# Final down-projection weight reuse, the look-ahead logic for weight splitting, input row-square placement, and flushing around table preloads

A Trainium2 kernel in Tile, reviewed for correctness before it was run.

## The reference

~~~python
import jax, jax.numpy as jnp
from jax import lax
import numpy as np
D_MODEL = 2048
BATCH = 1
SEQ = 256
DEPTH = 1
N_HEADS = 16
HEAD_DIM = D_MODEL // N_HEADS
ATTN_WIDTH = N_HEADS * HEAD_DIM
CONV_WIDTH = D_MODEL
CONV_KERNEL = 3
MOBA_BLOCK = 256
MOBA_TOPK = 3
Q_CHUNK = 16
D_FF = ((8 * D_MODEL // 3 + 255) // 256) * 256
RMS_EPS = 1e-6
IN_WIDTH = 3 * ATTN_WIDTH + 3 * CONV_WIDTH + 2 * D_MODEL
kernel_name = 'macaron_hybrid_moba_shortconv_alibi'
def rms_norm(x, g):
    xf = x.astype(jnp.float32)
    y = xf * lax.rsqrt(jnp.mean(xf * xf, axis=-1, keepdims=True) + RMS_EPS)
    return (y * g.astype(jnp.float32)).astype(x.dtype)
def swiglu(h, w_gate, w_up, w_down):
    return (jax.nn.silu(h @ w_gate) * (h @ w_up)) @ w_down
def alibi_slopes():
    return jnp.exp2(-8.0 * jnp.arange(1, N_HEADS + 1, dtype=jnp.float32) / N_HEADS)
def moba_attention(q, k, v):
    bsz, s, h, hd = q.shape
    nb = -(-s // MOBA_BLOCK)
    s_pad = nb * MOBA_BLOCK
    pad = ((0, 0), (0, s_pad - s), (0, 0), (0, 0))
    q, k, v = [jnp.pad(a, pad).transpose(0, 2, 1, 3) for a in (q, k, v)]
    kb = k.reshape(bsz, h, nb, MOBA_BLOCK, hd)
    vb = v.reshape(bsz, h, nb, MOBA_BLOCK, hd)
    slopes = alibi_slopes()
    scale = HEAD_DIM ** -0.5
    kmean = jnp.mean(kb.astype(jnp.float32), axis=3)
    gate = jnp.einsum('bhqd,bhnd->bhqn', q.astype(jnp.float32), kmean)
    qblk = jnp.arange(s_pad) // MOBA_BLOCK
    past = jnp.arange(nb)[None, :] < qblk[:, None]
    gate = jnp.where(past, gate, -jnp.inf)
    n_sel = min(MOBA_TOPK, nb)
    _, sel = lax.top_k(gate, n_sel)
    n_chunks = s_pad // Q_CHUNK
    q_chunks = jnp.moveaxis(q.reshape(bsz, h, n_chunks, Q_CHUNK, hd), 2, 0)
    sel_chunks = jnp.moveaxis(sel.reshape(bsz, h, n_chunks, Q_CHUNK, n_sel), 2, 0)
    starts = jnp.arange(n_chunks, dtype=jnp.int32) * Q_CHUNK
    bi = jnp.arange(bsz)[:, None, None, None]
    hi = jnp.arange(h)[None, :, None, None]
    offs = jnp.arange(MOBA_BLOCK)
    def one_chunk(args):
        qc, selc, start = args
        tq = start + jnp.arange(Q_CHUNK)
        own = start // MOBA_BLOCK
        kg = kb[bi, hi, selc]
        vg = vb[bi, hi, selc]
        ko = lax.dynamic_index_in_dim(kb, own, axis=2, keepdims=False)
        vo = lax.dynamic_index_in_dim(vb, own, axis=2, keepdims=False)
        kpos_sel = selc[..., None] * MOBA_BLOCK + offs
        dist_sel = (tq[:, None, None] - kpos_sel).astype(jnp.float32)
        s_sel = jnp.einsum('bhqd,bhqnjd->bhqnj', qc, kg,
                           preferred_element_type=jnp.float32) * scale
        s_sel = s_sel - slopes[:, None, None, None] * dist_sel
        s_sel = jnp.where((selc < own)[..., None], s_sel, -jnp.inf)
        kpos_own = own * MOBA_BLOCK + offs
        dist_own = (tq[:, None] - kpos_own[None, :]).astype(jnp.float32)
        s_own = jnp.einsum('bhqd,bhjd->bhqj', qc, ko,
                           preferred_element_type=jnp.float32) * scale
        s_own = s_own - slopes[:, None, None] * dist_own
        s_own = jnp.where(dist_own >= 0, s_own, -jnp.inf)
        scores = jnp.concatenate(
            [s_sel.reshape(bsz, h, Q_CHUNK, n_sel * MOBA_BLOCK), s_own], axis=-1)
        p = jax.nn.softmax(scores, axis=-1).astype(vg.dtype)
        p_sel = p[..., :n_sel * MOBA_BLOCK].reshape(bsz, h, Q_CHUNK, n_sel, MOBA_BLOCK)
        p_own = p[..., n_sel * MOBA_BLOCK:]
        return (jnp.einsum('bhqnj,bhqnjd->bhqd', p_sel, vg)
                + jnp.einsum('bhqj,bhjd->bhqd', p_own, vo))
    out = lax.map(one_chunk, (q_chunks, sel_chunks, starts))
    out = jnp.moveaxis(out, 0, 2).reshape(bsz, h, s_pad, hd)
    out = out.transpose(0, 2, 1, 3)[:, :s]
    return out.reshape(bsz, s, h * hd)
def short_conv(u, conv_w):
    rhs = conv_w[:, None, :]
    return lax.conv_general_dilated(
        u, rhs, window_strides=(1,), padding=[(CONV_KERNEL - 1, 0)],
        dimension_numbers=('NWC', 'WIO', 'NWC'), feature_group_count=u.shape[-1])
def hybrid_mixer(h, w_in, b_gate, conv_w, w_attn_out, w_conv_out, w_out):
    bsz, s, _ = h.shape
    z = h @ w_in
    cuts = np.cumsum([ATTN_WIDTH] * 3 + [CONV_WIDTH] * 3).tolist()
    q, k, v, gb, gc, xt, g_logits = jnp.split(z, cuts, axis=-1)
    g_logits = (g_logits + b_gate).astype(jnp.float32)
    g_attn = jax.nn.sigmoid(g_logits[..., :D_MODEL]).astype(h.dtype)
    g_conv = jax.nn.sigmoid(g_logits[..., D_MODEL:]).astype(h.dtype)
    shp = (bsz, s, N_HEADS, HEAD_DIM)
    y_attn = moba_attention(q.reshape(shp), k.reshape(shp), v.reshape(shp)) @ w_attn_out
    y_conv = (gb * short_conv(gc * xt, conv_w)) @ w_conv_out
    return (g_attn * y_attn + g_conv * y_conv) @ w_out
def setup_inputs(seed: int = 0) -> dict:
    key = jax.random.key(seed)
    ks = jax.random.split(key, 20)
    def nrm(k, shape, fan_in):
        return jax.random.normal(k, shape, jnp.float32) * (fan_in ** -0.5)
    def gain(k):
        return 1.0 + 0.01 * jax.random.normal(k, (DEPTH, D_MODEL), jnp.float32)
    return {
        'x': jax.random.normal(ks[0], (BATCH, SEQ, D_MODEL), jnp.float32),
        'ffn1_norm': gain(ks[1]),
        'ffn1_w_gate': nrm(ks[2], (DEPTH, D_MODEL, D_FF), D_MODEL),
        'ffn1_w_up': nrm(ks[3], (DEPTH, D_MODEL, D_FF), D_MODEL),
        'ffn1_w_down': nrm(ks[4], (DEPTH, D_FF, D_MODEL), D_FF),
        'mix_norm': gain(ks[5]),
        'w_in': nrm(ks[6], (DEPTH, D_MODEL, IN_WIDTH), D_MODEL),
        'b_gate': 0.01 * jax.random.normal(ks[7], (DEPTH, 2 * D_MODEL), jnp.float32),
        'conv_w': nrm(ks[8], (DEPTH, CONV_KERNEL, CONV_WIDTH), CONV_KERNEL),
        'w_attn_out': nrm(ks[9], (DEPTH, ATTN_WIDTH, D_MODEL), ATTN_WIDTH),
        'w_conv_out': nrm(ks[10], (DEPTH, CONV_WIDTH, D_MODEL), CONV_WIDTH),
        'w_out': nrm(ks[11], (DEPTH, D_MODEL, D_MODEL), D_MODEL),
        'ffn2_norm': gain(ks[12]),
        'ffn2_w_gate': nrm(ks[13], (DEPTH, D_MODEL, D_FF), D_MODEL),
        'ffn2_w_up': nrm(ks[14], (DEPTH, D_MODEL, D_FF), D_MODEL),
        'ffn2_w_down': nrm(ks[15], (DEPTH, D_FF, D_MODEL), D_FF),
        'final_norm': 1.0 + 0.01 * jax.random.normal(ks[16], (D_MODEL,), jnp.float32),
    }
def reference(x, ffn1_norm, ffn1_w_gate, ffn1_w_up, ffn1_w_down, mix_norm, w_in, b_gate,
              conv_w, w_attn_out, w_conv_out, w_out, ffn2_norm, ffn2_w_gate, ffn2_w_up,
              ffn2_w_down, final_norm):
    for l in range(DEPTH):
        x = x + 0.5 * swiglu(rms_norm(x, ffn1_norm[l]), ffn1_w_gate[l], ffn1_w_up[l], ffn1_w_down[l])
        x = x + hybrid_mixer(rms_norm(x, mix_norm[l]), w_in[l], b_gate[l], conv_w[l],
                             w_attn_out[l], w_conv_out[l], w_out[l])
        x = x + 0.5 * swiglu(rms_norm(x, ffn2_norm[l]), ffn2_w_gate[l], ffn2_w_up[l], ffn2_w_down[l])
    return rms_norm(x, final_norm)
_drawn_inputs = setup_inputs
def setup_inputs(seed=0):
    import zlib
    import numpy as np
    out = dict(_drawn_inputs(seed))
    spreads = {}
    factors = {'ffn1_norm': 8.0,
     'mix_norm': 17.389,
     'b_gate': 37.207,
     'ffn2_norm': 200.0,
     'final_norm': 196.115,
     'w_attn_out': 8.0}
    for name, (base, spread) in spreads.items():
        noise = np.random.default_rng([zlib.crc32(name.encode()), seed]).standard_normal(out[name].shape)
        drawn = base * np.exp(spread * noise) if base else spread * noise
        out[name] = __import__('jax').numpy.asarray(drawn.astype(out[name].dtype))
    for name, factor in factors.items():
        out[name] = (out[name] * factor).astype(out[name].dtype)
    return out
~~~

## The kernel before

This version passed the check below.

~~~python
from contextlib import ExitStack
import concourse.bass as bass
import concourse.tile as tile
from concourse import mybir
from concourse.masks import make_identity
from concourse._compat import with_exitstack
F32 = mybir.dt.float32
F32R = mybir.dt.float32r
AF = mybir.ActivationFunctionType
ALU = mybir.AluOpType
AX = mybir.AxisListType
P = 128
D = 2048
T = 256
FF = 5632
H = 16
ND = D // P
NF = FF // P
EPS = 1e-6
CK = 8
CW = CK * P
ROUNDS = ((0, 12), (12, 28), (28, 44))
NW = 4 * P
NB = D // NW
GK = 4
WARM = 6
RING = 17
LOAD_AHEAD = 6
SPLIT_AHEAD = 4
NEG = -3.0e38
G1, GM, G2, BG, CV = 0, 16, 32, 48, 80
NCST = 128
LINE = 32
SHIFT = 24
class Step:
    def __init__(self, chunks, pe, post=None, hold=None, shift=SHIFT):
        self.hold = hold
        self.shift = shift
        self.chunks = chunks
        self.pe = pe
        self.post = post
@with_exitstack
def macaron_kernel(ctx: ExitStack, tc: tile.TileContext, xT, xt, gf, cst, wg1, wu1, wd1, win, wv, wao,
                   wco, wo, wg2, wu2, wd2, out):
    nc = tc.nc
    pool = lambda name, bufs, **kw: ctx.enter_context(tc.tile_pool(name=name, bufs=bufs, **kw))
    const = pool("const", 1)
    wpool = pool("wpool", 5)
    hpool = pool("hpool", 4)
    lpool = pool("lpool", 4)
    work = pool("work", 2)
    pbig = pool("pbig", 5, space=bass.MemoryType.PSUM)
    patt = pool("patt", 1, space=bass.MemoryType.PSUM)
    ctx.enter_context(tc.manual_schedule())
    phase = {}
    def open_ring():
        phase["ctx"] = ExitStack()
        p = phase["ctx"].enter_context(tc.tile_pool(name="rpool", bufs=1))
        phase["ring"] = p.tile([P, RING, 2 * T], F32R, name="ring")
    def open_att():
        phase["ctx"] = ExitStack()
        phase["att"] = phase["ctx"].enter_context(tc.tile_pool(name="apool", bufs=2))
    def ring(k):
        return phase["ring"][:, k, :]
    const.tile([P, 3 * LINE], F32, name="pad")
    x = const.tile([P, 2, D], F32, name="x")
    xn = const.tile([P, ND, 2 * T], F32R, name="xn")
    at = const.tile([P, ND, 2 * T], F32R, name="at")
    sacc = const.tile([P, ND, T], F32, name="sacc")
    xin = sacc
    yout = sacc.rearrange("p a b -> p (a b)").rearrange("p (a b) -> p a b", b=D)
    cs = const.tile([P, NCST], F32, name="cs")
    ident = const.tile([P, P], F32, name="ident")
    dist = const.tile([P, 3 * P], F32, name="dist")
    work.tile([P, LINE + 120], F32, name="padw", tag="padw", bufs=1)
    def vec(off, i):
        return cs[:, off + i:off + i + 1]
    def f32(ap):
        return ap.bitcast(F32)
    def split_col(dst, src, gain=None):
        if gain is None:
            nc.scalar.copy(dst[:, 0:T], src)
            nc.vector.tensor_sub(dst[:, T:2 * T], src, f32(dst[:, 0:T]))
        else:
            nc.scalar.activation(dst[:, 0:T], src, AF.Copy, scale=gain)
            nc.vector.scalar_tensor_tensor(dst[:, T:2 * T], src, gain, f32(dst[:, 0:T]),
                                           op0=ALU.mult, op1=ALU.subtract)
    def psum_big(name):
        return pbig.tile([P, 2 * T], F32, name=name, tag="pbig")
    def tmp(name, n=T):
        t = work.tile([P, T + 8], F32, name=name, tag="tmp", bufs=8)
        return t[:, 0:n]
    R, rcol = {}, {}
    ssq = {}
    def row_square(tag, i, nb, junk):
        if tag not in ssq:
            ssq[tag] = work.tile([P, 2, NB], F32, name="ssq", tag="ssq", bufs=2)
        nc.scalar.activation(junk, x[:, i, nb * NW:(nb + 1) * NW], AF.Square,
                             accum_out=ssq[tag][:, i, nb:nb + 1])
    def row_square_in(i):
        if "f1" not in ssq:
            ssq["f1"] = work.tile([P, 2, NB], F32, name="ssq", tag="ssq", bufs=2)
        for nb in range(NB):
            nc.scalar.activation(at[:, i, :], x[:, i, nb * NW:(nb + 1) * NW], AF.Square,
                                 accum_out=ssq["f1"][:, i, nb:nb + 1])
    def norm_cols(tag, i0=0, i1=2):
        n = i1 - i0
        r = work.tile([P, 8], F32, name="rc", tag="rc", bufs=3)
        v, s, y = r[:, 0:n], r[:, 2:2 + n], r[:, 4:4 + n]
        nc.vector.reduce_sum(s, ssq[tag][:, i0:i1, :], axis=AX.X)
        nc.vector.tensor_scalar(v, s, 1.0 / D, EPS, op0=ALU.mult, op1=ALU.add)
        nc.scalar.activation(s, v, AF.Sqrt)
        nc.vector.reciprocal(y, s)
        nc.vector.tensor_mul(s, v, y)
        nc.vector.tensor_mul(s, s, y)
        nc.vector.tensor_scalar(s, s, -0.5, 1.5, op0=ALU.mult, op1=ALU.add)
        nc.vector.tensor_mul(r[:, 6:6 + n], y, s)
        rcol[tag] = r[:, 6:6 + n]
    def norm_row(tag):
        ps = patt.tile([P, 4 * P], F32, name="psT", tag="psT")
        for i in range(2):
            nc.tensor.matmul(ps[:, i * P:(i + 1) * P], rcol[tag][:, i:i + 1].to_broadcast([P, P]), ident,
                             start=True, stop=True)
        return ps
    def rows(tag):
        ps = norm_row(tag)
        R[tag] = work.tile([P, T], F32, name="R", tag="R", bufs=1)
        nc.vector.tensor_copy(R[tag], ps[:, 0:T])
    def job(name, chunks, rhs, post, hooks={}):
        n = sum(c[1] for c in chunks)
        def pe(parts):
            ps = psum_big("ps")
            k = 0
            for n_done, (hi, lo, nk) in enumerate(parts):
                for j in range(nk):
                    r = rhs(k)
                    nc.tensor.matmul(ps, hi[:, j * P:(j + 1) * P], r, start=(k == 0), stop=False)
                    nc.tensor.matmul(ps[:, 0:T], lo[:, j * P:(j + 1) * P], r[:, 0:T], start=False,
                                     stop=(k == n - 1))
                    k += 1
                hooks.get(n_done, lambda: None)()
                yield
            job_ps[name] = ps
        return Step(chunks, pe, lambda: post(job_ps.pop(name)))
    job_ps = {}
    def merged(ps, scale=None):
        c = tmp("c")
        nc.scalar.copy(c, ps[:, T:2 * T])
        t = tmp("t")
        nc.vector.tensor_add(t, ps[:, 0:T], c)
        return t
    def pieces(w, m, ck=CK):
        return [(w[m][:, k * P:(k + ck) * P], ck) for k in range(0, ND, ck)]
    def wide(w, nb, k0=0, k1=ND):
        return [(w[nb][:, k * NW:(k + 2) * NW], CK) for k in range(k0, k1, 2)]
    def wide_job(chunks, src, post, tiles=(0, 1)):
        n = 2 * len(chunks)
        held = []
        def pe(parts):
            pv = {i: psum_big("pv") for i in tiles}
            held.append(pv)
            k = 0
            for hi, lo, _ in parts:
                for j in range(2):
                    cols = slice(j * NW, (j + 1) * NW)
                    a = src(k)
                    for i in tiles:
                        xh = a[:, i * P:(i + 1) * P]
                        xl = a[:, T + i * P:T + (i + 1) * P]
                        nc.tensor.matmul(pv[i], xh, hi[:, cols], start=(k == 0), stop=False)
                        nc.tensor.matmul(pv[i], xh, lo[:, cols], start=False, stop=False)
                        nc.tensor.matmul(pv[i], xl, hi[:, cols], start=False, stop=(k == n - 1))
                    k += 1
                yield
        return Step(chunks, pe, [lambda q=q: q(held[0]) for q in post], shift=0)
    def turn(m, gain):
        tag = ("psT", "psV")[m % 2]
        ps = patt.tile([P, 4 * P], F32, name=tag, tag=tag)
        for i in range(2):
            nc.tensor.transpose(ps[:, i * P:(i + 1) * P], x[:, i, m * P:(m + 1) * P], ident)
        split_col(xn[:, m, :], ps[:, 0:T], vec(gain, m))
    def residual(nb, factor, tag, gain):
        cols = slice(nb * NW, (nb + 1) * NW)
        def add(pv):
            for i, acc in pv.items():
                if factor is None:
                    nc.vector.tensor_add(x[:, i, cols], acc, x[:, i, cols])
                else:
                    nc.vector.scalar_tensor_tensor(x[:, i, cols], acc, factor, x[:, i, cols],
                                                   op0=ALU.mult, op1=ALU.add)
                if tag is not None:
                    row_square(tag, i, nb, acc)
                if tag == "fin":
                    nc.vector.tensor_mul(yout[:, i, cols], x[:, i, cols], grow[nb])
                    if nb == NB - 1:
                        finish(i)
        if tag is None or tag == "fin":
            return [add]
        return [add, lambda _: None] + [lambda _, m=m: turn(m, gain) for m in range(4 * nb, 4 * nb + 4)]
    def finish(i):
        norm_cols("fin", i, i + 1)
        r = rcol["fin"]
        cuts = (0, 6, 11, 16) if i == 0 else (0, 4, 8, 12, 16)
        for q, (a, b) in enumerate(zip(cuts, cuts[1:])):
            cols = slice(a * P, b * P)
            if q % 2 == 0:
                nc.vector.tensor_scalar(yout[:, i, cols], yout[:, i, cols], r, None, op0=ALU.mult)
            else:
                nc.scalar.activation(yout[:, i, cols], yout[:, i, cols], AF.Copy, scale=r)
            nc.sync.dma_start(out[:, i, cols], yout[:, i, cols])
    grow = {}
    def load_gain(nb):
        grow[nb] = work.tile([P, NW], F32, name="grow", tag="grow", bufs=1)
        nc.sync.dma_start(grow[nb], gf[:, nb * NW:(nb + 1) * NW])
    steps = []
    def switch(opener):
        def pe(_):
            phase["ctx"].close()
            opener()
        steps.append(Step([], pe))
    def side_block(block, rhs, hooks):
        chunks = [(w[:, k * P:(k + GK) * P], GK) for k in range(0, ND, GK) for w, _ in block]
        ps = []
        def pe(parts):
            ps.extend(psum_big("ps") for _ in block)
            for n, (hi, lo, _) in enumerate(parts):
                k0, b = n // len(block) * GK, n % len(block)
                for j in range(GK):
                    k = k0 + j
                    r = rhs(k)
                    nc.tensor.matmul(ps[b], hi[:, j * P:(j + 1) * P], r, start=(k == 0), stop=False)
                    nc.tensor.matmul(ps[b][:, 0:T], lo[:, j * P:(j + 1) * P], r[:, 0:T], start=False,
                                     stop=(k == ND - 1))
                for h in hooks.get(n, ()):
                    h()
                yield
        return Step(chunks, pe, [lambda p=b[1], n=n: p(ps[n]) for n, b in enumerate(block)])
    def seam_hooks(tag):
        return {5: [lambda: norm_cols(tag)], 8: [lambda: rows(tag)]}
    def prepare(k0, k1):
        for k in range(k0, k1):
            split_col(xn[:, k, :], xin[:, k, :], vec(G1, k))
    def ffn(tag, wg, wu, wd, gain_next, next_tag, first=False):
        gates = {}
        block = []
        def gu(t):
            def post_g(ps):
                g = merged(ps)
                nc.vector.tensor_mul(g, g, R[tag][:, 0:T])
                s = tmp("silu")
                nc.scalar.activation(s, g, AF.Silu)
                gates[t] = s
            def post_u(ps):
                u = merged(ps)
                nc.vector.tensor_mul(u, u, R[tag][:, 0:T])
                hh = tmp("hh")
                nc.vector.tensor_mul(hh, u, gates.pop(t))
                split_col(ring(t % RING), hh)
            rhs = lambda k: xn[:, k, :]
            for which, w, post in (("g", wg, post_g), ("u", wu, post_u)):
                if len(block) < (4 if first else 3):
                    block.append((w[t], post))
                    if first and len(block) == 4:
                        hooks = {n: [lambda k=n + 4: prepare(k, k + 4)] for n in (0, 4, 8)}
                        hooks[1] = [lambda: fetch(0)]
                        hooks[5] = [lambda: fetch(1)]
                        hooks[12] = [lambda: row_square_in(0)]
                        steps.append(Step([], lambda _: None, hold=True))
                        steps.append(side_block(block, rhs, hooks))
                    elif not first and len(block) == 3:
                        steps.append(side_block(block, rhs, seam_hooks(tag)))
                    continue
                late = {}
                if first and (which, t) == ("g", 2):
                    late = {0: lambda: (row_square_in(1), norm_cols(tag)), 1: lambda: (rows(tag), release())}
                steps.append(job((tag, which, t), pieces(w, t), rhs, post, late))
        t = 0
        for r, (k0, k1) in enumerate(ROUNDS):
            while t < min(k1 + 1, NF):
                gu(t)
                t += 1
            last = r == len(ROUNDS) - 1
            for nb in range(NB):
                if last and nb == 1:
                    steps.append(Step([], lambda _: nc.scalar.preload_act_table(AF.Sqrt)))
                if last and next_tag == "fin":
                    steps.append(Step([], lambda _, nb=nb: load_gain(nb), hold=False))
                split_last = last and next_tag == "fin" and nb == NB - 1
                for tiles in ((0,), (1,)) if split_last else ((0, 1),):
                    steps.append(wide_job(wide(wd, nb, k0, k1), lambda k, k0=k0: ring((k0 + k) % RING),
                                          residual(nb, 0.5, next_tag if last else None, gain_next), tiles))
    def mixer(gain_next, next_tag):
        rhs = lambda k: xn[:, k, :]
        def scaled(ps):
            t = merged(ps)
            o = tmp("sc")
            nc.vector.tensor_mul(o, t, R["mix"][:, 0:T])
            return o
        held = {}
        block = []
        def win_job(part, c, post):
            if len(block) < 3:
                block.append((win[part * ND + c], post))
                if len(block) == 3:
                    steps.append(side_block(block, rhs, seam_hooks("mix")))
                return
            steps.append(job(("win", part, c), pieces(win, part * ND + c), rhs, post))
        for c in range(ND):
            def post_c(ps):
                held["C"] = scaled(ps)
            def post_x(ps):
                xx = scaled(ps)
                u = tmp("u", T + 2)
                nc.vector.memset(u[:, 0:2], 0.0)
                nc.vector.tensor_mul(u[:, 2:T + 2], held.pop("C"), xx)
                held["u"] = u
            def post_b(ps, c=c):
                b = scaled(ps)
                u = held.pop("u")
                y = tmp("cy")
                w = lambda j: vec(CV, 3 * c + j)
                nc.vector.tensor_scalar(y, u[:, 0:T], w(0), None, op0=ALU.mult)
                nc.vector.scalar_tensor_tensor(y, u[:, 1:T + 1], w(1), y, op0=ALU.mult, op1=ALU.add)
                nc.vector.scalar_tensor_tensor(y, u[:, 2:T + 2], w(2), y, op0=ALU.mult, op1=ALU.add)
                nc.vector.tensor_mul(y, y, b)
                split_col(ring(c), y)
            win_job(4, c, post_c)
            win_job(5, c, post_x)
            win_job(3, c, post_b)
        sig = {}
        def gate_job(part, m):
            def post(ps):
                t = scaled(ps)
                s = work.tile([P, T], F32, name="sig", tag="sig", bufs=4)
                nc.scalar.activation(s, t, AF.Sigmoid, bias=vec(BG, (part - 6) * ND + m))
                sig[part, m] = s
            win_job(part, m, post)
        def conv_out(m):
            def post(ps):
                t = merged(ps)
                nc.vector.tensor_mul(sacc[:, m, :], t, sig.pop((7, m)))
            steps.append(job(("co", m), pieces(wco, m), lambda k: ring(k), post))
        def attn_out(m):
            def post(ps):
                t = merged(ps)
                nc.vector.tensor_mul(t, t, sig.pop((6, m)))
                s = tmp("ss")
                nc.vector.tensor_add(s, t, sacc[:, m, :])
                split_col(ring(m), s)
            steps.append(job(("ao", m), pieces(wao, m), lambda k: at[:, k, :], post))
        gate_job(7, 0)
        gate_job(7, 1)
        for m in range(ND):
            conv_out(m)
            if m + 2 < ND:
                gate_job(7, m + 2)
        vt, qk = {}, {}
        def v_step(g):
            chunks = [(wv[g][:, j * CW:(j + 1) * CW], CK) for j in range(ND * 4 // CK)]
            def pe(parts):
                pv = [psum_big("pv0"), psum_big("pv1")]
                k = 0
                for hi, lo, _ in parts:
                    for j in range(CK // 4):
                        cols = slice(j * 4 * P, (j + 1) * 4 * P)
                        for i in range(2):
                            xh = xn[:, k, i * P:(i + 1) * P]
                            xl = xn[:, k, T + i * P:T + (i + 1) * P]
                            nc.tensor.matmul(pv[i], xh, hi[:, cols], start=(k == 0), stop=False)
                            nc.tensor.matmul(pv[i], xh, lo[:, cols], start=False, stop=False)
                            nc.tensor.matmul(pv[i], xl, hi[:, cols], start=False, stop=(k == ND - 1))
                        k += 1
                    yield
                vt[g] = pv
            def post():
                pv = vt[g]
                v = phase["att"].tile([P, 2, 4 * P], F32, name="v", tag="v")
                for i in range(2):
                    nc.scalar.activation(v[:, i, :], pv[i], AF.Copy, scale=rcol["mix"][:, i:i + 1])
                vt[g] = v
            return Step(chunks, pe, post, shift=0)
        scale = float(H) ** 0.0 * float(P) ** -0.5
        att = {}
        def stage_qk(h):
            def pe(_):
                q, k = qk.pop((0, h)), qk.pop((1, h))
                ps = patt.tile([P, 4 * P], F32, name="psS", tag="psS")
                nc.tensor.matmul(ps[:, 0:P], q[:, 0:P], k[:, 0:P], start=True, stop=True)
                nc.tensor.matmul(ps[:, P:3 * P], q[:, P:2 * P], k, start=True, stop=True)
                s = phase["att"].tile([P, 3 * P], F32, name="s", tag="s")
                slope = 2.0 ** (-8.0 * (h + 1) / H)
                nc.vector.scalar_tensor_tensor(s, dist, slope, ps[:, 0:3 * P], op0=ALU.mult, op1=ALU.add)
                nm = phase["att"].tile([P, 8], F32, name="nm", tag="nm")
                p = phase["att"].tile([P, 3 * P], F32, name="p", tag="p")
                for i, sl in ((0, slice(0, P)), (1, slice(P, 3 * P))):
                    nc.vector.reduce_max(nm[:, i:i + 1], s[:, sl], axis=AX.X, negate=True)
                for i, sl in ((0, slice(0, P)), (1, slice(P, 3 * P))):
                    nc.scalar.activation(p[:, sl], s[:, sl], AF.Exp, bias=nm[:, i:i + 1],
                                         accum_out=nm[:, 2 + i:3 + i])
                nc.vector.reciprocal(nm[:, 4:6], nm[:, 2:4])
                for i, sl in ((0, slice(0, P)), (1, slice(P, 3 * P))):
                    nc.vector.tensor_scalar(p[:, sl], p[:, sl], nm[:, 4 + i:5 + i], None, op0=ALU.mult)
                att[h] = p
            return Step([], pe)
        def stage_t(h):
            def pe(_):
                p = att.pop(h)
                ps = patt.tile([P, 4 * P], F32, name="psT", tag="psT")
                for i in range(3):
                    nc.tensor.transpose(ps[:, i * P:(i + 1) * P], p[:, i * P:(i + 1) * P], ident)
                pt = phase["att"].tile([P, 3 * P], F32, name="pt", tag="pt")
                nc.scalar.copy(pt, ps[:, 0:3 * P])
                att[h] = pt
            return Step([], pe)
        def stage_pv(h):
            def pe(_):
                pt = att.pop(h)
                v = vt[h // 4]
                j = h % 4
                ps = patt.tile([P, 4 * P], F32, name="psV", tag="psV")
                nc.tensor.matmul(ps[:, 0:T], v[:, 0, j * P:(j + 1) * P], pt[:, 0:T], start=True, stop=False)
                nc.tensor.matmul(ps[:, P:T], v[:, 1, j * P:(j + 1) * P], pt[:, T:3 * P], start=False, stop=True)
                split_col(at[:, h, :], ps[:, 0:T])
            return Step([], pe)
        def qk_job(which, h):
            def post(ps):
                t = merged(ps)
                o = phase["att"].tile([P, T], F32, name="qk", tag="qk", bufs=4)
                if which == 0:
                    nc.vector.scalar_tensor_tensor(o, t, scale, R["mix"][:, 0:T], op0=ALU.mult, op1=ALU.mult)
                else:
                    nc.vector.tensor_mul(o, t, R["mix"][:, 0:T])
                qk[which, h] = o
            win_job(which, h, post)
        later = []
        def drain():
            for entry in list(later):
                entry[0] -= 1
                if entry[0] <= 0:
                    steps.append(entry[1])
                    later.remove(entry)
        def after(h):
            later.extend([[2, stage_qk(h)], [3, stage_t(h)], [4, stage_pv(h)]])
        switch(open_att)
        for g in range(4):
            steps.append(v_step(g))
            drain()
            for h in range(4 * g, 4 * g + 4):
                qk_job(0, h)
                drain()
                qk_job(1, h)
                after(h)
                drain()
        for m in range(3):
            gate_job(6, m)
            drain()
        assert not later
        switch(open_ring)
        for m in range(ND):
            attn_out(m)
            if m + 3 < ND:
                gate_job(6, m + 3)
        for nb in range(NB):
            if nb == 1:
                steps.append(Step([], lambda _: nc.scalar.preload_act_table(AF.Sqrt)))
            steps.append(wide_job(wide(wo, nb), ring, residual(nb, None, next_tag, gain_next)))
    ffn("f1", wg1, wu1, wd1, GM, "mix", first=True)
    mixer(G2, "f2")
    ffn("f2", wg2, wu2, wd2, None, "fin")
    chunks = [c + (s.shift,) for s in steps for c in s.chunks]
    raw, split = [], []
    def load(n):
        while len(raw) < min(n, len(chunks)):
            src, nk, _ = chunks[len(raw)]
            w = wpool.tile([P, CW], F32, name="w", tag="w")
            nc.sync.dma_start(w[:, 0:nk * P], src)
            raw.append(w)
    def cut(n):
        while len(split) < min(n, len(chunks)):
            _, nk, off = chunks[len(split)]
            w = raw[len(split)][:, 0:nk * P]
            hi = hpool.tile([P, CW + 4 * LINE], F32R, name="hi", tag="hi")[:, off:off + nk * P]
            lo = lpool.tile([P, CW + 4 * LINE], F32R, name="lo", tag="lo")[:, off:off + nk * P]
            nc.scalar.copy(hi, w)
            nc.vector.tensor_sub(lo, w, f32(hi))
            split.append((hi, lo, nk))
    def fetch(i):
        nc.scalar.dma_start(x[:, i, :], xt[:, i, :])
    open_ring()
    nc.scalar.dma_start(xin[:, 0:2, :], xT[:, 0:2, :])
    nc.sync.dma_start(cs[:, 0:NCST], cst)
    load(1)
    nc.scalar.dma_start(xin[:, 2:4, :], xT[:, 2:4, :])
    load(3)
    nc.scalar.dma_start(xin[:, 4:8, :], xT[:, 4:8, :])
    load(5)
    nc.scalar.preload_act_table(AF.Sqrt)
    nc.vector.memset(x[:, 0, 0:T], 0.0)
    warm = patt.tile([P, 4 * P], F32, name="psS", tag="psS")
    for _ in range(WARM):
        nc.tensor.matmul(warm[:, 0:T], x[:, 0, 0:P], x[:, 0, 0:T], start=True, stop=True)
    make_identity(nc, ident)
    for q0, sl in ((0, slice(0, P)), (P, slice(P, 3 * P))):
        n = sl.stop - sl.start
        nc.gpsimd.iota(dist[:, sl], pattern=[[1, n]], base=-q0, channel_multiplier=-1,
                       allow_small_or_imprecise_dtypes=True)
        nc.gpsimd.affine_select(dist[:, sl], dist[:, sl], pattern=[[-1, n]], compare_op=ALU.is_ge,
                                fill=NEG, base=q0, channel_multiplier=1)
    prepare(0, 2)
    cut(1)
    prepare(2, 4)
    nc.scalar.dma_start(xin[:, 8:12, :], xT[:, 8:12, :])
    nc.scalar.dma_start(xin[:, 12:16, :], xT[:, 12:16, :])
    done = 0
    holding = False
    pending = []
    def release():
        nonlocal holding
        holding = False
    def flush(n=None):
        while pending and not holding and n != 0:
            pending.pop(0)()
            n = None if n is None else n - 1
    for s in steps:
        n = len(s.chunks)
        if s.hold is not None:
            holding = s.hold
        if not n:
            if s.hold is None:
                flush()
            s.pe(None)
            continue
        def parts(n=n):
            nonlocal done
            for _ in range(n):
                load(done + LOAD_AHEAD + 1)
                cut(done + SPLIT_AHEAD)
                yield split[done]
                done += 1
        gen = s.pe(parts())
        for _ in gen:
            flush(1)
        pending.extend(s.post if isinstance(s.post, list) else [s.post])
    flush()
    phase["ctx"].close()
_INS = ["xT", "xt", "gf", "cst", "wg1", "wu1", "wd1", "win", "wv", "wao", "wco", "wo", "wg2", "wu2", "wd2"]
def kernel(x, ffn1_norm, ffn1_w_gate, ffn1_w_up, ffn1_w_down, mix_norm, w_in, b_gate, conv_w, w_attn_out,
           w_conv_out, w_out, ffn2_norm, ffn2_w_gate, ffn2_w_up, ffn2_w_down, final_norm):
    import numpy as np
    import concourse.bacc as bacc
    from concourse.bass_utils import run_bass_kernel_spmd
    def cols(v):
        return np.asarray(v).reshape(-1, P).T
    def tiles(w):
        w = np.asarray(w).reshape(w.shape[-2:])
        k, n = w.shape
        return np.ascontiguousarray(w.reshape(k // P, P, n // P, P).transpose(2, 1, 0, 3)).reshape(n // P, P, k)
    def blocks(w):
        w = np.asarray(w).reshape(w.shape[-2:])
        k, n = w.shape
        w = w.reshape(k // P, P, n // NW, NW).transpose(2, 1, 0, 3)
        return np.ascontiguousarray(w).reshape(n // NW, P, k // P * NW)
    arrays = {
        "xT": np.ascontiguousarray(np.asarray(x)[0].T.reshape(ND, P, T).transpose(1, 0, 2)),
        "xt": np.ascontiguousarray(np.asarray(x)[0].reshape(2, P, D).transpose(1, 0, 2)),
        "gf": np.ascontiguousarray(np.broadcast_to(np.asarray(final_norm).reshape(1, D), (P, D))),
        "cst": np.ascontiguousarray(np.concatenate(
            [cols(ffn1_norm), cols(mix_norm), cols(ffn2_norm), cols(b_gate),
             np.asarray(conv_w)[0].reshape(3, ND, P).transpose(2, 1, 0).reshape(P, 3 * ND)], axis=1)),
        "wg1": tiles(ffn1_w_gate), "wu1": tiles(ffn1_w_up), "wd1": blocks(ffn1_w_down),
        "win": tiles(w_in), "wv": blocks(np.asarray(w_in)[0][:, 2 * D:3 * D]),
        "wao": tiles(w_attn_out), "wco": tiles(w_conv_out), "wo": blocks(w_out),
        "wg2": tiles(ffn2_w_gate), "wu2": tiles(ffn2_w_up), "wd2": blocks(ffn2_w_down),
    }
    nc = bacc.Bacc("TRN2", target_bir_lowering=False, num_devices=1)
    args = [nc.dram_tensor(f"in_{n}", arrays[n].shape, F32, kind="ExternalInput").ap() for n in _INS]
    args.append(nc.dram_tensor("out_y", (P, 2, D), F32, kind="ExternalOutput").ap())
    with tile.TileContext(nc) as tc:
        macaron_kernel(tc, *args)
    r = run_bass_kernel_spmd(nc, [{f"in_{n}": arrays[n] for n in _INS}], core_ids=[0])
    y = r.results[0]["out_y"]
    return np.ascontiguousarray(y.transpose(1, 0, 2)).reshape(1, T, D)
~~~

## The change

The last down-projection block used to stream its weights twice, once per token tile. The new `last_job` streams them once, keeps all eight hi/lo pairs on chip (four in the idle `at` buffer, four in the pools) and runs the second token tile from the kept copies, while the first tile's finish overlaps it. `advance` replaces the fixed look-ahead so that chunks with a home in `at` do not count against the four pool slots. The input row squares become one 2048-wide activation per tile, issued earlier, and the Sqrt preload steps no longer force a full flush of pending post-work.

~~~diff
--- before.py
+++ after.py
@@ -99,11 +99,11 @@
                              accum_out=ssq[tag][:, i, nb:nb + 1])
     def row_square_in(i):
         if "f1" not in ssq:
             ssq["f1"] = work.tile([P, 2, NB], F32, name="ssq", tag="ssq", bufs=2)
-        for nb in range(NB):
-            nc.scalar.activation(at[:, i, :], x[:, i, nb * NW:(nb + 1) * NW], AF.Square,
-                                 accum_out=ssq["f1"][:, i, nb:nb + 1])
+            nc.vector.memset(ssq["f1"], 0.0)
+        junk = at[:, 4 * i:4 * i + 4, :].rearrange("p a b -> p (a b)")
+        nc.scalar.activation(junk, x[:, i, :], AF.Square, accum_out=ssq["f1"][:, i, 0:1])
     def norm_cols(tag, i0=0, i1=2):
         n = i1 - i0
         r = work.tile([P, 8], F32, name="rc", tag="rc", bufs=3)
         v, s, y = r[:, 0:n], r[:, 2:2 + n], r[:, 4:4 + n]
@@ -152,28 +152,50 @@
     def pieces(w, m, ck=CK):
         return [(w[m][:, k * P:(k + ck) * P], ck) for k in range(0, ND, ck)]
     def wide(w, nb, k0=0, k1=ND):
         return [(w[nb][:, k * NW:(k + 2) * NW], CK) for k in range(k0, k1, 2)]
-    def wide_job(chunks, src, post, tiles=(0, 1)):
+    def wide_tile(pv, i, a, hi, lo, cols, start, stop):
+        xh = a[:, i * P:(i + 1) * P]
+        xl = a[:, T + i * P:T + (i + 1) * P]
+        nc.tensor.matmul(pv, xh, hi[:, cols], start=start, stop=False)
+        nc.tensor.matmul(pv, xh, lo[:, cols], start=False, stop=False)
+        nc.tensor.matmul(pv, xl, hi[:, cols], start=False, stop=stop)
+    def wide_job(chunks, src, post):
         n = 2 * len(chunks)
         held = []
         def pe(parts):
-            pv = {i: psum_big("pv") for i in tiles}
+            pv = {i: psum_big("pv") for i in range(2)}
             held.append(pv)
             k = 0
             for hi, lo, _ in parts:
                 for j in range(2):
-                    cols = slice(j * NW, (j + 1) * NW)
-                    a = src(k)
-                    for i in tiles:
-                        xh = a[:, i * P:(i + 1) * P]
-                        xl = a[:, T + i * P:T + (i + 1) * P]
-                        nc.tensor.matmul(pv[i], xh, hi[:, cols], start=(k == 0), stop=False)
-                        nc.tensor.matmul(pv[i], xh, lo[:, cols], start=False, stop=False)
-                        nc.tensor.matmul(pv[i], xl, hi[:, cols], start=False, stop=(k == n - 1))
+                    for i in range(2):
+                        wide_tile(pv[i], i, src(k), hi, lo, slice(j * NW, (j + 1) * NW), k == 0, k == n - 1)
                     k += 1
                 yield
         return Step(chunks, pe, [lambda q=q: q(held[0]) for q in post], shift=0)
+    def last_job(chunks, src, post):
+        n = 2 * len(chunks)
+        kept = []
+        def tile_chunk(pv, i, c):
+            for j in range(2):
+                k = 2 * c + j
+                wide_tile(pv, i, src(k), *kept[c][0:2], slice(j * NW, (j + 1) * NW), k == 0, k == n - 1)
+        def pe(parts):
+            first, second = psum_big("pv"), psum_big("pv")
+            for c, part in enumerate(parts):
+                kept.append(part)
+                tile_chunk(first, 0, c)
+                yield
+            for c in range(len(chunks)):
+                tile_chunk(second, 1, c)
+                if c == 0:
+                    post[0]({0: first})
+                yield
+            held.append(second)
+        held = []
+        chunks = [c + (h if h < 4 else None,) for h, c in enumerate(chunks)]
+        return Step(chunks, pe, [lambda: post[0]({1: held[0]})], shift=0)
     def turn(m, gain):
         tag = ("psT", "psV")[m % 2]
         ps = patt.tile([P, 4 * P], F32, name=tag, tag=tag)
         for i in range(2):
@@ -263,17 +285,18 @@
                     if first and len(block) == 4:
                         hooks = {n: [lambda k=n + 4: prepare(k, k + 4)] for n in (0, 4, 8)}
                         hooks[1] = [lambda: fetch(0)]
                         hooks[5] = [lambda: fetch(1)]
-                        hooks[12] = [lambda: row_square_in(0)]
+                        hooks[10] = [lambda: row_square_in(0)]
+                        hooks[15] = [lambda: row_square_in(1)]
                         steps.append(Step([], lambda _: None, hold=True))
                         steps.append(side_block(block, rhs, hooks))
                     elif not first and len(block) == 3:
                         steps.append(side_block(block, rhs, seam_hooks(tag)))
                     continue
                 late = {}
                 if first and (which, t) == ("g", 2):
-                    late = {0: lambda: (row_square_in(1), norm_cols(tag)), 1: lambda: (rows(tag), release())}
+                    late = {0: lambda: norm_cols(tag), 1: lambda: (rows(tag), release())}
                 steps.append(job((tag, which, t), pieces(w, t), rhs, post, late))
         t = 0
         for r, (k0, k1) in enumerate(ROUNDS):
             while t < min(k1 + 1, NF):
@@ -281,15 +304,14 @@
                 t += 1
             last = r == len(ROUNDS) - 1
             for nb in range(NB):
                 if last and nb == 1:
-                    steps.append(Step([], lambda _: nc.scalar.preload_act_table(AF.Sqrt)))
+                    steps.append(Step([], lambda _: nc.scalar.preload_act_table(AF.Sqrt), hold=False))
                 if last and next_tag == "fin":
                     steps.append(Step([], lambda _, nb=nb: load_gain(nb), hold=False))
-                split_last = last and next_tag == "fin" and nb == NB - 1
-                for tiles in ((0,), (1,)) if split_last else ((0, 1),):
-                    steps.append(wide_job(wide(wd, nb, k0, k1), lambda k, k0=k0: ring((k0 + k) % RING),
-                                          residual(nb, 0.5, next_tag if last else None, gain_next), tiles))
+                build = last_job if last and next_tag == "fin" and nb == NB - 1 else wide_job
+                steps.append(build(wide(wd, nb, k0, k1), lambda k, k0=k0: ring((k0 + k) % RING),
+                                   residual(nb, 0.5, next_tag if last else None, gain_next)))
     def mixer(gain_next, next_tag):
         rhs = lambda k: xn[:, k, :]
         def scaled(ps):
             t = merged(ps)
@@ -461,30 +483,43 @@
             if m + 3 < ND:
                 gate_job(6, m + 3)
         for nb in range(NB):
             if nb == 1:
-                steps.append(Step([], lambda _: nc.scalar.preload_act_table(AF.Sqrt)))
+                steps.append(Step([], lambda _: nc.scalar.preload_act_table(AF.Sqrt), hold=False))
             steps.append(wide_job(wide(wo, nb), ring, residual(nb, None, next_tag, gain_next)))
     ffn("f1", wg1, wu1, wd1, GM, "mix", first=True)
     mixer(G2, "f2")
     ffn("f2", wg2, wu2, wd2, None, "fin")
-    chunks = [c + (s.shift,) for s in steps for c in s.chunks]
+    chunks = [(c[0], c[1], s.shift, c[2] if len(c) > 2 else None) for s in steps for c in s.chunks]
     raw, split = [], []
     def load(n):
         while len(raw) < min(n, len(chunks)):
-            src, nk, _ = chunks[len(raw)]
+            src, nk = chunks[len(raw)][0:2]
             w = wpool.tile([P, CW], F32, name="w", tag="w")
             nc.sync.dma_start(w[:, 0:nk * P], src)
             raw.append(w)
     def cut(n):
         while len(split) < min(n, len(chunks)):
-            _, nk, off = chunks[len(split)]
+            _, nk, off, home = chunks[len(split)]
             w = raw[len(split)][:, 0:nk * P]
-            hi = hpool.tile([P, CW + 4 * LINE], F32R, name="hi", tag="hi")[:, off:off + nk * P]
-            lo = lpool.tile([P, CW + 4 * LINE], F32R, name="lo", tag="lo")[:, off:off + nk * P]
+            if home is None:
+                hi = hpool.tile([P, CW + 4 * LINE], F32R, name="hi", tag="hi")[:, off:off + nk * P]
+                lo = lpool.tile([P, CW + 4 * LINE], F32R, name="lo", tag="lo")[:, off:off + nk * P]
+            else:
+                hi, lo = (at[:, a:a + 2, :].rearrange("p a b -> p (a b)") for a in (2 * home, 8 + 2 * home))
             nc.scalar.copy(hi, w)
             nc.vector.tensor_sub(lo, w, f32(hi))
             split.append((hi, lo, nk))
+    def advance():
+        pooled = sum(c[3] is None for c in chunks[done:len(split)])
+        while len(split) < len(chunks):
+            if chunks[len(split)][3] is None:
+                if pooled == SPLIT_AHEAD:
+                    break
+                pooled += 1
+            load(len(split) + 1)
+            cut(len(split) + 1)
+        load(len(split) + LOAD_AHEAD + 1 - SPLIT_AHEAD)
     def fetch(i):
         nc.scalar.dma_start(x[:, i, :], xt[:, i, :])
     open_ring()
     nc.scalar.dma_start(xin[:, 0:2, :], xT[:, 0:2, :])
@@ -532,10 +567,9 @@
             continue
         def parts(n=n):
             nonlocal done
             for _ in range(n):
-                load(done + LOAD_AHEAD + 1)
-                cut(done + SPLIT_AHEAD)
+                advance()
                 yield split[done]
                 done += 1
         gen = s.pe(parts())
         for _ in gen:
~~~

## The check

The check is the build for the chip, then a run in the instruction-level simulator with its race detector on. The run must end, and the outputs must be finite and agree with the reference within bounds. The ways it can end:

A. it passes
B. a data race: two accesses to the same memory (SBUF, PSUM or DRAM) that nothing orders, a PSUM bank conflict among them
C. a semaphore race: a wait that different increments can meet, or an increment or clear that is not ordered with a wait and can change what the wait sees
D. deadlock or hang: instructions wait on each other for ever, whether the build finds the cycle, the simulator stops, or the run times out
E. NaN or inf turns up in an output or on the way
F. wrong values: finite, but they differ from the reference by more than the check allows
G. a read of memory that was never written or still holds another tile's data, or an access out of bounds
H. the build refuses the kernel: no space, an operand or instruction that the hardware rules do not allow, or a check of the builder such as low-precision accumulation
I. the chip stops the program with an error

## The review, before the run

**Kept weights in `last_job` (highest risk).** `wide(wd, 3, 28, 44)` gives 8 chunks, L0 to L7. L0–L3 carry a home. Their hi parts take `at` rows 0–7 and their lo parts rows 8–15, two rows of 512 each, so 1024 columns = `nk * P`. No two regions overlap. `at` is last read by `attn_out` in the mixer, and nothing in the second FFN touches it. Its writes and reads go through the same tile, so they are tracked.

L4–L7 need four hi and four lo slots, and `hpool` and `lpool` have 4 each. No chunk follows L7, so nothing reclaims these slots before the second pass reads them.

**`advance`, traced from block nb=2 (chunks c0–c7).**
- At done=c4 it cuts c7, which makes pooled = 4. It then passes L0–L3 without counting them and breaks at L4.
- At c5, c6, c7 and L0 it cuts L4, L5, L6 and L7. Each takes the slot of c4 to c7, whose matmuls are already emitted because `done += 1` runs only on resume.
- For ordinary chunks it reduces to split = done+4 and raw = done+7, as before.

**`wpool` (5 slots).** Raw n reuses the slot of raw n−5. The final `load(len(split) + 3)` reaches index split+2, which needs raw split−3, already cut. The inner load is less demanding. The four home cuts issued together wait only on DMAs whose slots were freed by earlier cuts, so there is no cycle.

**`grow` (bufs=1).** The `hold=False` preload step means `load_gain(1)` is now emitted before block 0's add reads `grow[0]`. The sync queue therefore stalls until that add.
- Ahead of the add, DVE has only the cut of nb1 c3. Raw is already loaded through nb1 c5, ahead of the gain DMA.
- For nb=3, all raw chunks including L7 are queued by c5 of block 2, so cutting L7 does not wait behind `grow[3]`.
- The old version already had this order for nb=2 and nb=3. No deadlock found.

**Flush removal.** At nb==1 the FFN1 and `wo` queues hold add, a no-op and four turns. The next block has 8 yields, so they drain in time. `xn` has no remaining readers of the old contents when `turn` overwrites it. For "fin" only one add is pending, and it flushes on the next block's first yield.

**PSUM.** `first` and `second` replace two single-tile jobs, and `pbig` keeps 5 banks. `patt` keeps three tags, for 8 banks in all. Each accumulator starts at k==0 and stops at k==15 (n = 16). `first` is read only after its stop matmul.

**Finish order.** `post[0]({0: first})` runs after the second pass's c0. Block 2's add was flushed at L0, so `ssq["fin"][:, 0, :]` has all four entries before `finish(0)`. Tile 1 is handled by the final `flush()`, before the ring pool closes. Ring rows 28–43 (mod 17) are not overwritten during the second pass.

**Row squares.** Input is `[P, 2048]`, and junk is `at` rows 4i to 4i+3 flattened to 2048, so the shapes match. The memset covers the three columns per tile that are no longer written, so `reduce_sum` reads no NaN. Fetches at hooks 1 and 5 precede squares at hooks 10 and 15; the block has 16 chunks, so hook 15 exists. `norm_cols` follows in the next job. One sum over 2048 instead of four partial sums changes only rounding.

**Build rules.** The `at` views are contiguous, already F32R and written by the same copy and subtract. Slicing a rearranged view already occurs with `yout`. `(h if h < 4 else None,)` is a one-element tuple, and the four-field unpack matches the rebuilt `chunks`. No new SBUF is allocated.

**Least trust:** `advance` running past home chunks while the last four pool slots stay held. The slot count comes out at exactly four.

Chances: A 91%, B 2%, C 0.5%, D 3%, E 0.5%, F 1%, G 1%, H 1%, I 0%.

Forecast: A

## The result

The version passed the check. It also gave the right result on a Trainium2 chip.

## Why

The pass and the chip run show that the version holds as a whole. The reasons below are read from the code, and every slip named is not run.

**Kept weights.** `last_job` needs all eight hi/lo pairs alive until its second pass. The line `(h if h < 4 else None,)` sends the first four chunks, L0–L3, to `at`. Hi parts take rows 0–7 and lo parts rows 8–15, 1024 columns each, with no overlap. The other four, L4–L7, fill `hpool` and `lpool`, which have exactly 4 slots each.

`advance` counts only chunks whose home is `None` and breaks at `pooled == SPLIT_AHEAD`. Traced from block nb=2, it cuts c7 and L0–L3 at c4, then L4, L5, L6 and L7 at c5, c6, c7 and L0. Each pooled cut reuses the slot of a chunk whose matmuls are already emitted, and no later chunk asks for a slot.

With `h < 3` there would be five pooled chunks for four slots. L7's cut would take L3's slot and wait for L3's second-pass matmuls. Those stand later in PE order than the first-pass matmuls on L7, which need that cut. That is a deadlock.

**The single `grow` slot.** Since the preload step at nb==1 now has `hold=False`, `load_gain(1)` is emitted before block 0's add, the reader of `grow[0]`. The code order at that point is:

1. the `grow[1]` DMA on the sync queue;
2. the cut of nb1 c3 on ScalarE and VectorE;
3. the add of block 0 on VectorE.

The DMA waits for the add, and the add stands behind the cut. The cut's raw data was queued before the DMA, because `load(len(split) + LOAD_AHEAD + 1 - SPLIT_AHEAD)` keeps raws three ahead of splits, through nb1 c5. For `grow[3]`, the raw of L7 is already queued at c5 of block 2.

Without that margin, the raw load of nb1 c3 would stand behind the `grow[1]` DMA on the sync queue, and the wait would close into a cycle. The earlier version, which passed, already emitted `load_gain(2)` and `load_gain(3)` ahead of the pending add.

**Dropped flush.** In the last round of FFN1 and in the `wo` blocks, `residual` returns six entries: the add, a no-op and four turns. The next block yields eight times with `flush(1)` each time, so the queue empties in time.

**Row squares.** `reduce_sum` still reads all four columns of `ssq["f1"]`, while the square now writes only column 0 of each tile. `nc.vector.memset(ssq["f1"], 0.0)` supplies the other three. Without it, `reduce_sum` would read memory that was never written. The junk view is 4 rows × 512 = 2048 wide, which matches `x[:, i, :]`.

**PSUM and finish.** `first` and `second` each run their own chain, starting at k==0 and stopping at k==15. Block 2's add is flushed at the first yield of `last_job`, so the fourth column of `ssq["fin"]` for tile 0 is the last one missing when `post[0]({0: first})` runs. That call writes the column and then calls `finish(0)`.

**Not settled.** No run leaves one of these parts out, so the evidence does not show which margins are needed. It also does not show how close the numbers come to the bounds, or whether the change saves time.

## On a chip

The Sqrt preload now stands ahead of block 0's Square work, as it already stood ahead of that of blocks 1 to 3, and the Trainium skill's page "ScalarE: Activation LUTs" says that a function missing from the active set writes wrong values on the chip without a fault, although the compiler back end normally places the loads. Whether the simulator models this is not shown. The reported chip run gave the right result, which settles it for that run.

## The review in hindsight

The review was right. The deciding step was the trace of `advance`: "At c5, c6, c7 and L0 it cuts L4, L5, L6 and L7. Each takes the slot of c4 to c7, whose matmuls are already emitted because `done += 1` runs only on resume." That turns a worry about held slots into a count of exactly four, with nothing left to claim them.

The second useful step was the `grow` paragraph. It noticed that `hold=False` moves `load_gain(1)` ahead of the add, a side effect that is not visible in the changed line itself. It ruled the cycle out with queue positions: "Raw is already loaded through nb1 c5, ahead of the gain DMA". It also checked that the passing version had the same order for later blocks.

The dropped flush was closed by number as well, with six entries against eight yields. No real flaw was found in the steps that carry the forecast.

## What to carry to other kernels

When a change keeps buffers alive for a second pass, count the held slots against the pool size, and check that no later first write wants one of them before that pass ends. When a flush is removed, list which reads now come after a reload of the same single slot, and place each DMA and each compute instruction in its queue to see whether the wait can close. When fewer columns of a reduced buffer are written, check that something else writes the rest, with a value that leaves the reduction unchanged.
